# A change to a kernel

A Trainium2 kernel in raw Bass. Each change is traced through the code before it is run; then its result is given, and at the end why.

## The inputs

From the reference program:

~~~python
D_MODEL = 1024
BATCH = 1
SEQ = 512
DEPTH = 1
MIX_WIDTH = D_MODEL
POOL_WIDTH = D_MODEL // 4
POOL_WINDOWS = (2, 4, 8, 16)
POOL_GROUP = POOL_WIDTH // len(POOL_WINDOWS)
HEAD_DIM = 64
ATTN_WIDTH = MIX_WIDTH - POOL_WIDTH
N_HEADS = ATTN_WIDTH // HEAD_DIM
DILATED_CONFIGS = ((128, 1), (512, 4), (2048, 16))
BLOCK = 128
ROPE_THETA = 10000.0
IN_WIDTH = POOL_WIDTH + 3 * ATTN_WIDTH
_FF_RAW = -(-8 * D_MODEL // 3)
D_FF = ((_FF_RAW + 255) // 256) * 256
EPS = 1e-6
DEPTH_2 = 2
CHUNK = 64
N_MIXERS = 2
RET_HEADS = 4
RET_QK_DIM = 256
RET_V_DIM = 512
RET_IN = 2 * RET_HEADS * RET_QK_DIM + 2 * RET_HEADS * RET_V_DIM
SB_HEADS = 16
SB_HEAD_DIM = D_MODEL // SB_HEADS
SB_QBLOCK = 128
FFN_HIDDEN = -(-(8 * D_MODEL) // (3 * 256)) * 256
N_RET = (DEPTH_2 + 1) // 2
N_SB = DEPTH_2 // 2
_drawn_inputs = setup_inputs
def setup_inputs(seed=0):
    out = dict(first_inputs(seed))
    for name, value in second_inputs(seed + 1).items():
        if name != "x":
            out[name + "_2"] = value
    return out
def setup_inputs(seed=0):
    import zlib
    import numpy as np
    out = dict(_drawn_inputs(seed))
    spreads = {}
    factors = {'mix_norm_2': 3.348,
     'ffn_norm_2': 4.622,
     'ret_out_norm_2': 7.667,
     'sb_q_norm_2': 99.496,
     'sb_k_norm_2': 99.315}
    for name, (base, spread) in spreads.items():
        noise = np.random.default_rng([zlib.crc32(name.encode()), seed]).standard_normal(out[name].shape)
        drawn = base * np.exp(spread * noise) if base else spread * noise
        out[name] = __import__('jax').numpy.asarray(drawn.astype(out[name].dtype))
    for name, factor in factors.items():
        out[name] = (out[name] * factor).astype(out[name].dtype)
    return out
~~~

## The kernel

This version passes the check below. Parts that the changes do not touch are left out, as marked.

~~~python
from contextlib import ExitStack
import numpy as np
import concourse.bass as bass
from concourse import mybir
P = 128
T = 512
D = 1024
DC = D // P
FF = 2816
FC = FF // P
HALF = FC // 2
POOL_TILES = 2
PAIRS1 = 6
RET_H, RET_QT, RET_VT = 4, 2, 4
PAIRS3 = 8
TB = T // P
# ... lines 17 to 22 left out
U_POOL = 0
U_ATTN = U_POOL + POOL_TILES
# ... lines 25 to 40 left out
G_POOL = 8 * DC
# ... lines 42 to 45 left out
G_COLS = G_EPS + 1
WIDE = 1280
T_AT = [0, 512, 1024, 896]
# ... lines 49 to 51 left out
def s_width(block):
    return P * (block + 1)
class Unit:
    def __init__(self, first, i=0, step=0):
        assert step % 2 == 0
        self.s = first % 2
        self.m = i * (step // 2) + first // 2 if step else first // 2
        self.first = first
    def __add__(self, n):
        u = Unit(self.first + n)
        u.m = self.m + ((self.first + n) // 2 - self.first // 2)
        return u
    @property
    def index(self):
        return self.m * 2 + self.s
class Steps:
    def __init__(self, eng, sem):
        self.eng, self.sem, self.base, self.n, self.start = eng, sem, 0, 0, 0
    def at(self, index, per, but=0):
        self.n = 0
        self.base = index * per + (self.start - but)
    def end(self, count=None):
        self.start += self.n if count is None else count
        self.base, self.n = self.start, 0
    def done(self, ins):
        ins.then_inc(self.sem, 1)
        self.n += 1
    def wait(self, back=0):
        self.eng.wait_ge(self.sem, self.base + self.n - back)
def build(nc, ins, out_t):
    ctx = ExitStack()
    with ctx:
# ... lines 84 to 87 left out
        def sem(name):
            return ctx.enter_context(nc.semaphore(name))
        X = sb("X", [P, DC, T])
        HH = sb("HH", [P, DC, T], F32R)
        HL = sb("HL", [P, DC, T], F32R)
        RAW = [sb(f"RAW{s}", [P, HALF, P]) for s in range(2)]
        WH = [sb(f"WH{s}", [P, HALF, P], F32R) for s in range(2)]
        WL = [sb(f"WL{s}", [P, HALF, P], F32R) for s in range(2)]
        RB = sb("RB", [P, T])
        ACC = sb("ACC", [P, T])
        SQ = [sb(f"SQ{s}", [P, T]) for s in range(2)]
        GAINS = sb("GAINS", [P, G_COLS])
        RBT = sb("RBT", [P, TB])
        IDENT = sb("IDENT", [P, P])
        MEAN = sb("MEAN", [P, P])
        def scratch(tensors):
            with ExitStack() as stack:
                return [alloc(stack, *t) for t in tensors]
        MH, ML, G1, SG, U1, HD, F = scratch([
# ... lines 107 to 117 stand in the diff
        M2H, M2L, CS2, SN2, DECAY, QT2, KT2, SC2, VT2, O2, SG2, TA, TC = scratch([
            ("M2H", [P, RET_H * RET_VT, T], F32R), ("M2L", [P, RET_H * RET_VT, T], F32R), ("CS2", [P, T]),
            ("SN2", [P, T]), ("DECAY", [P, T]), ("QT2", [P, RET_QT, T]), ("KT2", [P, RET_QT, T]), ("SC2", [P, WIDE]),
            ("VT2", [P, TB, T]), ("O2", [P, RET_VT, T]), ("SG2", [P, RET_VT, T]), ("TA", [P, T]), ("TC", [P, T])])
        (M3H, M3L, QT3, KT3, VZ3, QS, V3, RQ, ZS, LG, SP, SPH, SPL, MASK, TRI32, LATER, ALL, HEADMEAN) = scratch([
            ("M3H", [P, DC, T], F32R), ("M3L", [P, DC, T], F32R), ("QT3", [P, 2, T]), ("KT3", [P, 2, T]),
            ("VZ3", [P, 2, 2, TB, P]), ("QS", [P, 2, T]), ("V3", [P, T]), ("RQ", [P, 2, T]), ("ZS", [P, 2, WIDE]),
            ("LG", [P, 2, WIDE]), ("SP", [P, 2, WIDE]), ("SPH", [P, 2, WIDE], F32R), ("SPL", [P, 2, WIDE], F32R),
# ... lines 126 to 132 stand in the diff
        s_raw = [sem(f"raw_landed{s}") for s in range(2)]
        s_hi = sem("weights_hi")
        s_lo = sem("weights_lo")
        s_hi_used = sem("weights_hi_used")
        s_unit = sem("unit_done")
# ... lines 138 to 159 left out
        s_m_hi = sem("mixed_hi")
        s_m = sem("mixed_ready")
# ... lines 162 to 165 left out
        def wait_unit(eng, u):
            eng.wait_ge(s_unit, u.index + 1)
        def split_hi(act, u, chunks):
            if not chunks:
                return
            act.wait_ge(s_raw[u.s], u.m * 16 + 16)
            if not (isinstance(u.m, int) and u.index < 2):
                act.wait_ge(s_hi_used, u.index - 1)
            act.copy(WH[u.s][:, 0:chunks, :], RAW[u.s][:, 0:chunks, :]).then_inc(s_hi, 1)
        def use_unit(pe, u, bank, chunks, xh, xl, k0=0, start=True, stop=True, before=None):
            if before is not None:
# ... lines 177 to 188 stand in the diff
                               stop=(stop and c == chunks - 1))
            mm.then_inc(s_unit, 1)
        def start_unit(pe, u, bank, chunks, xh, xl, before, k0=0, start=True):
            wh, wl = WH[u.s], WL[u.s]
            pe.wait_ge(s_hi, u.index + 1)
            pe.wait_ge(s_lo, u.index + 1)
            for c in range(chunks - 1):
                before(k0 + c)
                pe.matmul(bank, wh[:, c, :], xh[:, k0 + c, :], start=(start and c == 0), stop=False)
                pe.matmul(bank, wh[:, c, :], xl[:, k0 + c, :], start=False, stop=False)
                pe.matmul(bank, wl[:, c, :], xh[:, k0 + c, :], start=False, stop=False)
        def finish_unit(pe, u, bank, chunks, xh, xl, before, k0=0, stop=True):
            wh, wl, c = WH[u.s], WL[u.s], chunks - 1
            before(k0 + c)
            pe.matmul(bank, wh[:, c, :], xh[:, k0 + c, :], start=False, stop=False)
            pe.matmul(bank, wh[:, c, :], xl[:, k0 + c, :], start=False, stop=False).then_inc(s_hi_used, 1)
# ... lines 205 to 212 stand in the diff
        a_v = sem("a_v_ready")
        a_scores = sem("a_scores_ready")
        a_mask_start = sem("a_masking_started")
# ... lines 216 to 221 stand in the diff
        a_pt_dve = sem("a_probs_copied_vector")
        a_pv = sem("a_values_summed")
        a_zero = sem("a_zeroed")
        p_u = sem("p_u_ready")
        p_d = sem("p_differences_ready")
        p_y = sem("p_products_ready")
        p_yt = sem("p_scaled")
        p_hi = sem("p_hi")
        p_m = sem("p_ready")
        r_tab = sem("r_tables_landed")
        r_dec = sem("r_decay_landed")
        r_cs = sem("r_tables_scaled")
        r_qk = sem("r_qk_ready")
        r_taken = sem("r_bank_taken")
        r_sc = sem("r_scores_ready")
        r_w = sem("r_scores_weighted")
# ... lines 238 to 275 left out
        def _(sp):
            def load_unit(u, source, chunks):
                if not (isinstance(u.m, int) and u.index < 2):
                    sp.wait_ge(s_lo, u.index - 1)
                sp.dma_start(RAW[u.s][:, 0:chunks, :], source).then_inc(s_raw[u.s], 16)
            sp.dma_start(GAINS[:], ins["gains"]).then_inc(s_gains, 16)
            at = {False: 0, True: 0}
# ... lines 283 to 302 left out
        def _(pool):
            def split_lo(u, chunks):
                pool.wait_ge(s_hi, u.index + 1)
                if not (isinstance(u.m, int) and u.index < 2):
                    pool.wait_ge(s_unit, u.index - 1)
# ... lines 308 to 314 stand in the diff
            def scale_f(n):
                pool.wait_ge(s_rb, n + 1)
                for c in range(1, DC):
                    pool.tensor_tensor(F[:, c, :], F[:, c, :], RB[:], ALU.mult).then_inc(s_f, 1)
# ... lines 319 to 322 left out
            for count, chunks in stretches:
# ... lines 324 to 332 left out
                if first == U_SB + 2:
                    pool.wait_ge(s_unit, U_SB)
# ... lines 335 to 340 left out
        def _(pe):
# ... lines 342 to 346 left out
            def ready_h_and_mean(which, n):
                def before(k):
                    pe.wait_ge(s_squared, 8 * n + k + 1)
                    pe.matmul(B[7][:], MEAN[:], SQ[k % 2][:], start=(k == 0), stop=(k == DC - 1),
                              skip_group_check=True).then_inc(s_sq_used, 1)
                    pe.wait_ge(s_h, 8 * which + k + 1)
                return before
            def ffn(f, u0, before, n=None):
                def pair(i, before=None):
                    if before is None:
                        pe.wait_ge(s_gate, i + FC * f)
# ... lines 358 to 360 left out
                    if before is None:
                        pe.wait_ge(s_up, i + FC * f)
# ... lines 363 to 366 left out
            def outputs(o, u0, per, chunks, xh, xl, before, started=False):
                def two(i, before=None):
                    for b in range(2):
                        if before is None:
                            pe.wait_ge(s_taken, i * 2 + (8 * o + b - 1))
                        for q in range(per):
                            use_unit(pe, Unit(u0 + per * b + q, i, 2 * per), B[b][:], chunks, xh, xl,
                                     k0=chunks * q, start=(q == 0), stop=(q == per - 1),
                                     before=before if b == 0 else None)
                if started:
                    for b in range(2):
                        finish_unit(pe, Unit(u0 + b), B[b][:], chunks, xh, xl, before)
                else:
                    two(0, before)
                with pe.Fori(1, DC // 2) as i:
                    two(i)
            def ready_m1(k):
                if k >= POOL_TILES:
# ... lines 385 to 481 stand in the diff
            use_unit(pe, Unit(0), B[0][:], DC, HH, HL, before=ready_h(0))
            pe.wait_ge(s_const, 16 * N_CONST)
# ... lines 484 to 492 stand in the diff
                attn_stage((i * 2 + 3, i + 1), 1, i * 2 + 2, 0)
            attn_stage(None, None, PAIRS1 - 1, 1)
            outputs(0, U_OUT1, 1, DC, M1H, M1L, ready_m1, started=True)
            mean_of_sum(1)
            ffn(0, U_FFN1, ready_h_and_mean(1, 2))
            pe.wait_ge(s_gate, FC)
            outputs(1, U_DOWN1, 2, HALF, MH, ML, lambda k: pe.wait_ge(s_m, M_BASE[1] + k + 1))
# ... lines 500 to 503 left out
            def ret_head(h, first):
# ... lines 505 to 508 left out
                def project_v(n):
                    u = unit(n)
                    pe.wait_ge(s_hi, u.index + 1)
                    pe.wait_ge(s_lo, u.index + 1)
                    for k in range(2):
# ... lines 514 to 516 left out
                        wh, wl = (w[u.s][:, RET_VT * k:RET_VT * (k + 1), :] for w in (WH, WL))
                        for tb in range(TB):
                            xh, xl = (x[:, c, P * tb:P * tb + P] for x in (HH, HL))
                            pe.matmul(B[tb][:], xh, wh, start=(c == 0), stop=False)
                            mm = pe.matmul(B[tb][:], xl, wh, start=False, stop=False)
                            if k == 1 and tb == TB - 1:
                                mm.then_inc(s_hi_used, 1)
                            mm = pe.matmul(B[tb][:], xh, wl, start=False, stop=(c == DC - 1))
                    mm.then_inc(s_unit, 1)
                def values(d, bank):
                    for sb_ in range(TB):
                        mm = pe.matmul(B[bank][:, P * sb_:T], VT2[:, sb_, P * d:P * d + P],
                                       SC2[:, T_AT[sb_]:T_AT[sb_] + t_width(sb_)], start=(sb_ == 0),
                                       stop=(sb_ == TB - 1))
                    mm.then_inc(r_pv, 1)
# ... lines 532 to 543 left out
                if first:
                    pe.wait_ge(s_rb, 4 + 1)
                    for tb in range(TB):
                        mm = pe.transpose(B[7][:, P * tb:P * tb + P], RB[:, P * tb:P * tb + P], IDENT[:])
# ... lines 548 to 557 left out
                for sb_, bank, at in ((0, 4, 0), (1, 5, 0), (3, 5, 384), (2, 6, 0)):
                    w = t_width(sb_)
                    for c in range(RET_QT):
                        mm = pe.matmul(B[bank][:, at:at + w], KT2[:, c, P * sb_:P * sb_ + P], QT2[:, c, P * sb_:T],
# ... lines 562 to 587 left out
            def start_out(b):
                if b == 0:
                    pe.wait_ge(b_vs, PAIRS3)
                else:
                    pe.wait_ge(b_v, 2 * PAIRS3)
                start_unit(pe, Unit(U_OUT3 + b), B[b][:], DC, M3H, M3L, ready_m3)
            def stick_stage(j, jp, a, ap):
# ... lines 595 to 597 left out
                def z(h):
# ... lines 599 to 605 left out
                    for sb_, bank, at in ((0, 2, 0), (1, 3, 0), (3, 3, 384), (2, 4, 0)):
                        w = t_width(sb_)
                        mm = pe.matmul(B[bank][:, at:at + w], KT3[r, ap, P * sb_:P * sb_ + P],
# ... lines 609 to 632 left out
                def values(h, a, ap):
                    hd = a * 2 + h
                    pe.wait_ge(b_w, hd + 1)
                    if h == 0:
                        pe.wait_ge(b_v, a * 2 + 2)
                        if not (isinstance(a, int) and a == 0):
                            pe.wait_ge(s_m, a + M_BASE[4])
                    for sb_ in range(TB):
                        w = t_width(sb_)
                        mm = pe.matmul(B[7][:, P * sb_:T], VZ3[:, ap, h, sb_, :],
                                       ZS[:, h, T_AT[sb_]:T_AT[sb_] + w], start=(h == 0 and sb_ == 0),
                                       stop=(h == 1 and sb_ == TB - 1), skip_group_check=True)
                    mm.then_inc(b_pv, 1)
# ... lines 646 to 683 left out
                if j is not None:
                    pe.wait_ge(b_vs, jj + 1)
                    pe.wait_ge(b_qs, jj * 2 + 2)
                    for tb in range(TB):
                        mm = pe.transpose(B[1][:, P * tb:P * tb + P], V3[:, P * tb:P * tb + P], IDENT[:])
# ... lines 689 to 705 left out
        def _(act):
# ... lines 707 to 733 left out
            def outputs(o, n, u0, per, chunks, chunks_after, gain_post=None, gain_next=None):
                def two(i, after):
                    for b in range(2):
# ... lines 737 to 740 left out
                        if gain_post is not None:
                            act.wait_ge(s_unit, Unit(u0 + per * b + per - 1, i, 2 * per).index + 1)
# ... lines 743 to 765 left out
            for c in range(DC):
# ... lines 767 to 769 left out
                if c == 0:
                    split_hi(act, Unit(0), DC)
            split_hi(act, Unit(1), DC)
# ... lines 773 to 784 stand in the diff
                    act.wait_ge(a_negmax, hd + 1)
                    for tb in range(TB):
# ... lines 787 to 842 stand in the diff
                attn_stage((i * 2 + 3, i + 1), 1, i * 2 + 2, 0)
            attn_stage(None, None, PAIRS1 - 1, 1)
            outputs(0, 1, U_OUT1, 1, DC, DC, gain_post=G_POST1)
# ... lines 846 to 855 left out
            def ret_tail(h, splits):
                act.preload_act_table_set(LOG_EXP)
                act.wait_ge(r_mean, h + 1)
                act.activation(ACC[:], B[7][:], ACT.Ln, bias=EPSC, scale=D / (RET_VT * P)).then_inc(r_root, 1)
                act.wait_ge(r_root, h + 1)
                act.activation(ACC[:], ACC[:], ACT.Exp, scale=-0.5).then_inc(r_ro, 1)
                for d in range(RET_VT):
# ... lines 863 to 865 left out
                    act.copy(M2H[:, h * RET_VT + d, :], O2[:, d, :]).then_inc(s_m_hi, 1)
            def ret_head(h):
# ... lines 868 to 870 left out
                def copy_v(tb):
                    act.activation(VT2[:, tb, :], B[tb][:], ACT.Copy, scale=RBT[:, tb:tb + 1]).then_inc(r_v, 1)
# ... lines 873 to 922 left out
            def stick_stage(j, jp, a, ap):
# ... lines 924 to 947 left out
                def mixed_hi(a):
                    act.wait_ge(b_pv, a * 2 + 2)
                    act.copy(M3H[:, a, :], B[7][:]).then_inc(s_m_hi, 1)
# ... lines 951 to 1009 left out
        def _(dve):
            steps = Steps(dve, s_dve)
# ... lines 1012 to 1038 left out
            def outputs(o, n, u0, per, post, which=None, g=None):
                def two(i):
                    for b in range(2):
                        c = i * 2 + b
                        if not post:
                            wait_unit(dve, Unit(u0 + per * b + per - 1, i, 2 * per))
# ... lines 1045 to 1054 left out
            def after_post(base, which, g):
                for c in range(DC + 1):
                    if c < DC:
                        if c == 0:
                            dve.tensor_tensor(F[:, c, :], F[:, c, :], RB[:], ALU.mult).then_inc(s_f0, 1)
# ... lines 1060 to 1066 left out
            zero_sum(0)
            dve.wait_ge(s_gains, 16)
            for c in range(DC):
                dve.wait_ge(s_x_in[c // 2], 16)
# ... lines 1071 to 1077 stand in the diff
                dve.tensor_tensor(UP[:, t, pad:], B[t][:], RB[:], ALU.mult).then_inc(p_u, 1)
            for tab in (CS1, SN1):
# ... lines 1080 to 1123 stand in the diff
                    dve.wait_ge(a_masked, hd * 4 + 4)
                    dve.tensor_scalar(NM[:, h, :], MX[:, h, :], -0.125, None, ALU.mult).then_inc(a_negmax, 1)
# ... lines 1126 to 1171 stand in the diff
                ins.then_inc(PSTEP, 1)
                pn[0] += 1
                dve.wait_ge(PSTEP, pn[0])
            def doubled(dst, src, by, rows=slice(0, P)):
                pstep(dve.tensor_tensor(dst[rows, pad:], src[rows, pad:], src[rows, pad - by:pad + T - by], ALU.add))
            dve.wait_ge(p_u, 2)
            def pools(t):
                doubled(WA, UP[:, t, :], 1)
                doubled(WB, WA, 2)
                if t:
                    doubled(WA, WB, 4)
                    doubled(WB, WA, 8)
# ... lines 1184 to 1200 stand in the diff
            rnorm(2)
            ffn(0, U_FFN1)
            outputs(1, 3, U_DOWN1, 2, True)
            rnorm(3)
# ... lines 1205 to 1207 left out
            dve.tensor_tensor(CS2[:], CS2[:], RB[:], ALU.mult).then_inc(r_cs, 1)
            dve.tensor_tensor(SN2[:], SN2[:], RB[:], ALU.mult).then_inc(r_cs, 1)
            dve.wait_ge(r_cs, 2)
            RET_STEPS = 2 * 3 + RET_VT
            def ret_tail(h):
                dve.wait_ge(r_ro, h + 1)
                for d in range(RET_VT):
# ... lines 1215 to 1219 left out
                    steps.wait()
                    dve.tensor_tensor(O2[:, d, :], O2[:, d, :], SG2[:, d, :], ALU.mult).then_inc(r_p, 1)
# ... lines 1222 to 1224 left out
            def ret_head(h):
# ... lines 1226 to 1229 left out
                def rotate(n, dst):
                    x1, x2 = (B[b][:] for b in ((4, 5), (6, 0))[n])
                    wait_unit(dve, unit(4 + 2 * n))
                    steps.done(dve.tensor_tensor(TA[:], x1, CS2[:], ALU.mult))
                    steps.done(dve.tensor_tensor(dst[:, 1, :], x1, SN2[:], ALU.mult))
                    wait_unit(dve, unit(5 + 2 * n))
                    steps.done(dve.tensor_tensor(TC[:], x2, SN2[:], ALU.mult))
                    steps.wait()
                    dve.tensor_tensor(dst[:, 0, :], TA[:], TC[:], ALU.subtract).then_inc(r_qk, 1)
                    dve.wait_ge(r_qk, h * 4 + 2 * n + 1)
                    dve.tensor_tensor(TA[:], x2, CS2[:], ALU.mult).then_inc(r_taken, 2)
                    dve.wait_ge(r_taken, h * TAKEN + (2 * n + 2))
                    dve.tensor_tensor(dst[:, 1, :], dst[:, 1, :], TA[:], ALU.add).then_inc(r_qk, 1)
                    dve.wait_ge(r_qk, h * 4 + 2 * n + 2)
                def scale(n, bank, dst, done):
# ... lines 1245 to 1289 left out
            def stick_stage(j, jp, a, ap):
# ... lines 1291 to 1359 left out
                if j is not None:
# ... lines 1361 to 1364 left out
                    dve.tensor_tensor(V3[:], B[0][:], RB[:], ALU.mult).then_inc(b_vs, 1)
# ... lines 1366 to 1376 left out
            stick_stage(None, None, PAIRS3 - 1, 1)
            outputs(4, 7, U_OUT3, 1, False, 5, G_FFN3)
            rnorm(7)
            ffn(2, U_FFN3)
            outputs(5, None, U_DOWN3, 2, False)
# ... lines 1382 to 1396 stand in the diff
    branches = ((dist >= 0) & (dist <= P)).astype(int)
    for dilation in (4, 16):
        branches += (dist >= 0) & (dist % dilation == 0)
    out["bias"] = np.where(branches > 0, 8.0 * np.log(np.maximum(branches, 1)), -1e30)
    gamma = 1.0 - 2.0 ** (-5.0 - np.arange(RET_H))
# ... lines 1402 to 1417 left out
    return np.stack(parts, axis=1).reshape(-1, *parts[0].shape[1:])
def layout(i):
# ... lines 1420 to 1425 left out
        tiles = ret[2 * nq + RET_VT * h:2 * nq + RET_VT * (h + 1)]
        ret_parts.append(tiles.reshape(RET_VT, P, DC // 2, 2, P).transpose(2, 1, 3, 0, 4).reshape(-1, P, DC, P))
        for base, per in ((0, RET_QT), (nq, RET_QT), (2 * nq + nv, RET_VT)):
# ... lines 1429 to 1447 left out
    w_pool = np.zeros((P, POOL_TILES, P), np.float32)
# ... lines 1449 to 1458 left out
def kernel(**inputs):
# ... lines 1460 to 1464 left out
    ins = {k.removeprefix("in_"): nc.dram_tensor(k, a.shape, mybir.dt.from_np(a.dtype), kind="ExternalInput").ap()
# ... lines 1466 to 1471 left out
~~~

## The check

Each version is built for the chip and then run in the instruction-level simulator with its race detector on. The run must end, and the outputs must be finite and agree with the reference within bounds. A version can fail by a data race, a semaphore race, a deadlock, NaN or inf, wrong values, a read of memory that it has not written, or a refusal by the build. The simulator fills memory that was never written with NaN and refuses most reads of bytes that still belong to an earlier tile.

## Change 1, to the kernel above

~~~diff
--- before.py
+++ after.py
@@ -107,11 +107,11 @@
             ("MH", [P, FC, T], F32R), ("ML", [P, FC, T], F32R), ("G1", [P, T]), ("SG", [P, T]),
             ("U1", [P, T]), ("HD", [P, T]), ("F", [P, DC, T])])
         pad = 16
-        (M1H, M1L, QT1, KT1, VZ1, QC, RT, PR, PT, BIAS, CS1, SN1, SWAP, V1, MX, NM, DEN, RD,
+        (M1H, M1L, QT1, KT1, VN1, QC, RT, PR, PT, BIAS, CS1, SN1, V1, MX, NM, DEN, RD,
          UP, WA, WB, INV, DF, YT, WPOOL) = scratch([
              ("M1H", [P, DC, T], F32R), ("M1L", [P, DC, T], F32R), ("QT1", [P, 2, T]), ("KT1", [P, 2, T]),
-             ("VZ1", [P, 2, 2, TB, P]), ("QC", [P, 2, T]), ("RT", [P, 2, T]), ("PR", [P, 2, WIDE]),
-             ("PT", [P, 2, WIDE]), ("BIAS", [P, T]), ("CS1", [P, T]), ("SN1", [P, T]), ("SWAP", [P, P]),
+             ("VN1", [P, 2, TB, P]), ("QC", [P, 2, T]), ("RT", [P, 2, T]), ("PR", [P, 2, WIDE]),
+             ("PT", [P, 2, WIDE]), ("BIAS", [P, T]), ("CS1", [P, T]), ("SN1", [P, T]),
              ("V1", [P, T]), ("MX", [P, 2, TB]), ("NM", [P, 2, TB]), ("DEN", [P, 2, TB]), ("RD", [P, 2, TB]),
              ("UP", [P, POOL_TILES, pad + T]), ("WA", [P, pad + T]), ("WB", [P, pad + T]),
              ("INV", [P, POOL_TILES, T]), ("DF", [P, POOL_TILES, T]), ("YT", [P, T]), ("WPOOL", [P, POOL_TILES, P])])
@@ -126,7 +126,7 @@
             ("MASK", [P, T]), ("TRI32", [P, 2 * P]), ("LATER", [P, P], F32R), ("ALL", [P, P], F32R),
             ("HEADMEAN", [P, P])])
         CONSTS = [(IDENT[:], "ident"), (MEAN[:], "mean"), (BIAS[:], "bias"), (CS1[:], "cos1"), (SN1[:], "sin1"),
-                  (SWAP[:], "swap"), (INV[:], "inv_counts"), (WPOOL[:], "w_pool")]
+                  (INV[:], "inv_counts"), (WPOOL[:], "w_pool")]
         N_CONST = len(CONSTS)
         SUMS = {0: 1, 1: 2, 3: 3, 5: 4, 6: 5, 7: 6}
         B = [ctx.enter_context(nc.psum_tensor(f"B{n}", [P, T], F32)) for n in range(8)]
@@ -177,12 +177,17 @@
                 start_unit(pe, u, bank, chunks, xh, xl, before, k0, start)
                 finish_unit(pe, u, bank, chunks, xh, xl, before, k0, stop)
                 return
-            wh, wl = WH[u.s], WL[u.s]
+            high_part(pe, u, bank, chunks, xh, xl, k0, start)
+            low_part(pe, u, bank, chunks, xh, k0, stop)
+        def high_part(pe, u, bank, chunks, xh, xl, k0=0, start=True):
+            wh = WH[u.s]
             pe.wait_ge(s_hi, u.index + 1)
             for c in range(chunks):
                 pe.matmul(bank, wh[:, c, :], xh[:, k0 + c, :], start=(start and c == 0), stop=False)
                 mm = pe.matmul(bank, wh[:, c, :], xl[:, k0 + c, :], start=False, stop=False)
             mm.then_inc(s_hi_used, 1)
+        def low_part(pe, u, bank, chunks, xh, k0=0, stop=True):
+            wl = WL[u.s]
             pe.wait_ge(s_lo, u.index + 1)
             for c in range(chunks):
                 mm = pe.matmul(bank, wl[:, c, :], xh[:, k0 + c, :], start=False,
@@ -205,8 +210,9 @@
             pe.matmul(bank, wl[:, c, :], xh[:, k0 + c, :], start=False, stop=stop).then_inc(s_unit, 1)
         block = ctx.enter_context(nc.Block())
         M_BASE = [0, PAIRS1, PAIRS1 + FC, PAIRS1 + FC + 16, PAIRS1 + 2 * FC + 16, PAIRS1 + 2 * FC + 16 + PAIRS3]
-        a_copied = sem("a_qk_copied")
-        a_swapped = sem("a_qk_swapped")
+        a_cos = sem("a_qk_times_cosine")
+        a_swapped = sem("a_qk_halves_swapped")
+        a_sin = sem("a_qk_times_sine")
         a_qk = sem("a_qk_ready")
         a_vs = sem("a_v_scaled")
         a_vt = sem("a_v_turned")
@@ -216,6 +222,7 @@
         a_masked = sem("a_scores_masked")
         a_negmax = sem("a_negmax_ready")
         a_exp = sem("a_exp_done")
+        a_recip = sem("a_reciprocal_ready")
         a_probs = sem("a_probs_ready")
         a_turned = sem("a_probs_turned")
         a_pt_act = sem("a_probs_copied_scalar")
@@ -308,7 +315,6 @@
                 pool.tensor_tensor(WL[u.s][:, 0:chunks, :], RAW[u.s][:, 0:chunks, :],
                                    WH[u.s][:, 0:chunks, :].bitcast(F32), ALU.subtract).then_inc(s_lo, 1)
             pool.memset(RB[:], 0.0).then_inc(s_warm, 1)
-            pool.memset(VZ1[:], 0.0).then_inc(a_zero, 1)
             pool.memset(UP[:], 0.0).then_inc(a_zero, 1)
             pool.memset(WA[:], 0.0).then_inc(a_zero, 1)
             pool.memset(WB[:], 0.0).then_inc(a_zero, 1)
@@ -385,97 +391,102 @@
                     pe.wait_ge(s_m, k - POOL_TILES + 1)
             def start_out(b):
                 if b == 0:
-                    pe.wait_ge(a_v, 2 * PAIRS1)
+                    pe.wait_ge(a_vs, PAIRS1)
                 else:
-                    pe.wait_ge(a_qk, 2 * PAIRS1)
+                    pe.wait_ge(a_v, PAIRS1)
                 start_unit(pe, Unit(U_OUT1 + b), B[b][:], DC, M1H, M1L, ready_m1)
+            def pool_product(t):
+                pe.wait_ge(p_d, t + 1)
+                if t:
+                    pe.wait_ge(p_yt, t)
+                pe.matmul(B[7][:], WPOOL[:, t, :], DF[:, t, :], start=True, stop=True).then_inc(p_y, 1)
             def attn_stage(j, jp, a, ap):
                 u = None if j is None else Unit(U_ATTN + 3 * jp, j[1], 6)
                 jj = None if j is None else j[0]
-                def scores(h):
-                    hd = a * 2 + h
+                first = isinstance(jj, int) and jj == 0
+                first_a = isinstance(a, int) and a == 0
+                def scores():
                     pe.wait_ge(a_qk, a * 2 + 2)
-                    if not (isinstance(a, int) and a * 2 + h == 0):
-                        pe.wait_ge(a_masked, hd * 4)
+                    if not first_a:
+                        pe.wait_ge(a_pt_act, a * 2)
+                        pe.wait_ge(a_pt_dve, a * 4)
+                    for h, tb, bank, at in ((0, 1, 4, 0), (1, 3, 5, 0), (0, 3, 2, 0), (1, 2, 6, 0), (0, 2, 3, 0),
+                                            (1, 1, 4, 256), (0, 0, 3, 384), (1, 0, 6, 384)):
+                        w = s_width(tb)
+                        r = slice(64 * h, 64 * h + 64)
+                        pe.matmul(B[bank][:, at:at + w], QT1[r, ap, P * tb:P * tb + P], KT1[r, ap, 0:w],
+                                  start=True, stop=True).then_inc(a_scores, 1)
+                def turn(h):
+                    hd = a * 2 + h
+                    pe.wait_ge(a_probs, hd * 4 + 4)
+                    if h == 0:
+                        pe.wait_ge(a_masked, a * 8 + 8)
+                    else:
                         pe.wait_ge(a_pt_dve, hd * 2)
-                    r = slice(64 * h, 64 * h + 64)
-                    for tb, (bank, at) in ((3, (2, 0)), (2, (3, 0)), (0, (3, 384)), (1, (4, 0))):
-                        w = s_width(tb)
-                        mm = pe.matmul(B[bank][:, at:at + w], QT1[r, ap, P * tb:P * tb + P], KT1[r, ap, 0:w],
-                                       start=True, stop=True)
-                    mm.then_inc(a_scores, 1)
-                def turn(h):
-                    hd = a * 2 + h
-                    pe.wait_ge(a_probs, hd * 4 + 4)
-                    if isinstance(a, int) and a * 2 + h == 0:
-                        pe.wait_ge(p_yt, POOL_TILES)
-                    else:
-                        pe.wait_ge(a_pt_act, hd)
-                        pe.wait_ge(a_pt_dve, hd * 2)
-                    for blocks in (((0, 5, 0),), ((1, 6, 0), (3, 6, 384)), ((2, 4, 256),)):
+                    full, rest = ((2, 3), (5, 6))[h]
+                    for blocks in (((0, full, 0),), ((1, rest, 0), (3, rest, 384)), ((2, 4, 256 * h),)):
                         for sb_, bank, at in blocks:
                             for tb in range(sb_, TB):
                                 col = S_AT[tb] + P * sb_
                                 o = at + P * (tb - sb_)
                                 mm = pe.transpose(B[bank][:, o:o + P], PR[:, h, col:col + P], IDENT[:])
                         mm.then_inc(a_turned, 1)
-                def values(h, a, ap):
-                    hd = a * 2 + h
-                    pe.wait_ge(a_pt_act, hd + 1)
-                    pe.wait_ge(a_pt_dve, hd * 2 + 2)
-                    if h == 0:
-                        pe.wait_ge(a_v, a * 2 + 2)
-                        if not (isinstance(a, int) and a == 0):
-                            pe.wait_ge(s_m, a)
+                def values(a, ap):
+                    pe.wait_ge(a_pt_act, a * 2 + 2)
+                    pe.wait_ge(a_pt_dve, a * 4 + 4)
+                    pe.wait_ge(a_v, a + 1)
+                    if isinstance(a, int) and a == 0:
+                        pe.wait_ge(p_yt, POOL_TILES)
+                    else:
+                        pe.wait_ge(s_m, a)
                     for sb_ in range(TB):
                         w = t_width(sb_)
-                        mm = pe.matmul(B[7][:, P * sb_:T], VZ1[:, ap, h, sb_, :],
-                                       PT[:, h, T_AT[sb_]:T_AT[sb_] + w], start=(h == 0 and sb_ == 0),
-                                       stop=(h == 1 and sb_ == TB - 1), skip_group_check=True)
+                        for h in range(2):
+                            mm = pe.matmul(B[7][64 * h:64 * h + 64, P * sb_:T], VN1[:, ap, sb_, 64 * h:64 * h + 64],
+                                           PT[:, h, T_AT[sb_]:T_AT[sb_] + w], start=(sb_ == 0),
+                                           stop=(sb_ == TB - 1), skip_group_check=True)
                     mm.then_inc(a_pv, 1)
-                def swap(n):
-                    pe.wait_ge(a_copied, jj * 2 + n + 1)
-                    pe.matmul(B[n][:], SWAP[:], QC[:, n, :], start=True, stop=True).then_inc(a_swapped, 1)
-                first = isinstance(jj, int) and jj == 0
-                if a is not None:
-                    scores(0)
+                def turn_v():
+                    pe.wait_ge(a_vs, a + 1)
+                    pe.wait_ge(a_qk, a * 2 + 2)
+                    for tb in range(TB):
+                        mm = pe.transpose(B[1][:, P * tb:P * tb + P], V1[:, P * tb:P * tb + P], IDENT[:])
+                    mm.then_inc(a_vt, 1)
+                if a is not None:
+                    scores()
+                    turn_v()
                 if j is not None:
                     if not first:
-                        pe.wait_ge(a_v, jj * 2)
+                        pe.wait_ge(a_vs, jj)
                     else:
                         pe.wait_ge(p_u, 1)
                     use_unit(pe, u, B[0][:], DC, HH, HL)
                 if a is not None:
-                    if not (isinstance(a, int) and a == 0):
-                        values(1, a - 1, 1 - ap)
+                    if first_a:
+                        pool_product(0)
+                    else:
+                        values(a - 1, 1 - ap)
                     if j is None:
                         start_out(0)
-                    turn(0)
+                        turn(0)
+                        start_out(1)
+                        turn(1)
+                        values(a, ap)
                 if j is not None:
                     if not first:
-                        pe.wait_ge(a_qk, jj * 2)
+                        pe.wait_ge(a_v, jj)
                     else:
                         pe.wait_ge(p_u, 2)
                     use_unit(pe, u + 1, B[1][:], DC, HH, HL)
-                    swap(0)
-                if a is not None:
-                    scores(1)
-                    if j is None:
-                        start_out(1)
-                    values(0, a, ap)
-                if j is not None:
-                    swap(1)
+                    if a is not None:
+                        turn(0)
                     pe.wait_ge(a_qk, jj * 2 + 1)
-                    use_unit(pe, u + 2, B[0][:], DC, HH, HL)
-                if a is not None:
-                    turn(1)
-                if j is not None:
-                    pe.wait_ge(a_vs, jj + 1)
-                    for tb in range(TB):
-                        mm = pe.transpose(B[0][:, P * tb:P * tb + P], V1[:, P * tb:P * tb + P], IDENT[:])
-                    mm.then_inc(a_vt, 1)
-                elif a is not None:
-                    values(1, a, ap)
+                    high_part(pe, u + 2, B[0][:], DC, HH, HL)
+                    if a is not None:
+                        turn(1)
+                    low_part(pe, u + 2, B[0][:], DC, HH)
+                    if first_a:
+                        pool_product(1)
             pe.wait_ge(s_warm, 1)
             for _ in range(5):
                 pe.matmul(B[7][:], RB[:, 0:P], RB[:], start=True, stop=True)
@@ -484,9 +495,6 @@
             mean_of_sum(0)
             use_unit(pe, Unit(1), B[1][:], DC, HH, HL)
             attn_stage((0, 0), 0, None, None)
-            for t in range(POOL_TILES):
-                pe.wait_ge(p_d, t + 1)
-                pe.matmul(B[5 + t][:], WPOOL[:, t, :], DF[:, t, :], start=True, stop=True).then_inc(p_y, 1)
             attn_stage((1, 0), 1, 0, 0)
             with pe.Fori(0, PAIRS1 // 2 - 1) as i:
                 attn_stage((i * 2 + 2, i + 1), 0, i * 2 + 1, 1)
@@ -773,12 +781,20 @@
             root(0)
             split_hi(act, Unit(2), DC)
             split_hi(act, Unit(3), DC)
+            def pool_scale(t):
+                act.wait_ge(p_y, t + 1)
+                if t:
+                    act.wait_ge(p_m, t)
+                act.activation(YT[:], B[7][:], ACT.Copy, scale=GAINS[:, G_POOL + t:G_POOL + t + 1])\
+                   .then_inc(p_yt, 1)
+                act.wait_ge(p_yt, t + 1)
+                act.copy(M1H[:, t, :], YT[:]).then_inc(p_hi, 1)
             def attn_stage(j, jp, a, ap):
                 u = None if j is None else Unit(U_ATTN + 3 * jp, j[1], 6)
                 jj = None if j is None else j[0]
-                first = isinstance(jj, int) and jj == 0
+                first_a = isinstance(a, int) and a == 0
                 def mixed_hi(a):
-                    act.wait_ge(a_pv, a * 2 + 2)
+                    act.wait_ge(a_pv, a + 1)
                     act.copy(M1H[:, a + POOL_TILES, :], B[7][:]).then_inc(s_m_hi, 1)
                 def exps(h):
                     hd = a * 2 + h
@@ -787,56 +803,49 @@
                         p = PR[:, h, S_AT[tb]:S_AT[tb] + s_width(tb)]
                         act.activation(p, p, ACT.Exp, bias=NM[:, h, tb:tb + 1], scale=0.125,
                                        accum_out=DEN[:, h, tb:tb + 1]).then_inc(a_exp, 1)
-                def copy_qk(n):
-                    act.wait_ge(s_unit, (u + n).index + 1)
-                    if not first:
-                        act.wait_ge(a_qk, jj * 2 + n - 1)
-                    act.copy(QC[:, n, :], B[n][:]).then_inc(a_copied, 1)
+                def swap_halves(n):
+                    act.wait_ge(a_cos, jj * 2 + n + 1)
+                    for q in range(4):
+                        o = q ^ 1
+                        act.copy(QC[32 * o:32 * o + 32, n, :], B[n][32 * q:32 * q + 32, :]).then_inc(a_swapped, 1)
                 def copy_probs(h):
                     hd = a * 2 + h
                     act.wait_ge(a_turned, hd * 3 + 2)
-                    if not (isinstance(a, int) and a == 0):
-                        act.wait_ge(a_pv, hd - 1)
-                    act.copy(PT[:, h, 512:1024], B[6][:]).then_inc(a_pt_act, 1)
-                if a is not None:
+                    if not first_a:
+                        act.wait_ge(a_pv, a)
+                    act.copy(PT[:, h, 512:1024], B[(3, 6)[h]][:]).then_inc(a_pt_act, 1)
+                def copy_v():
+                    act.wait_ge(a_vt, a + 1)
+                    if not (isinstance(a, int) and a < 2):
+                        act.wait_ge(a_pv, a - 1)
+                    act.copy(VN1[:, ap, :, :], B[1][:].rearrange("p (t d) -> p t d", t=TB)).then_inc(a_v, 1)
+                if a is not None:
+                    copy_v()
                     exps(0)
                 if j is not None:
                     split_hi(act, u + 2, DC)
-                    copy_qk(0)
-                if a is not None:
-                    if not (isinstance(a, int) and a == 0):
-                        mixed_hi(a - 1)
+                if a is not None:
+                    exps(1)
+                if j is not None:
+                    swap_halves(0)
+                if first_a:
+                    pool_scale(0)
+                elif a is not None:
+                    mixed_hi(a - 1)
+                if j is not None:
+                    split_hi(act, u + 3, DC)
+                    swap_halves(1)
+                if a is not None:
                     copy_probs(0)
                 if j is not None:
-                    split_hi(act, u + 3, DC)
-                    copy_qk(1)
-                if a is not None:
-                    exps(1)
-                if j is not None:
                     split_hi(act, u + 4, DC)
                 if a is not None:
                     copy_probs(1)
-                if j is not None:
-                    act.wait_ge(a_vt, jj + 1)
-                    if first:
-                        act.wait_ge(a_zero, 1)
-                    if not (isinstance(jj, int) and jj < 2):
-                        act.wait_ge(a_pv, jj * 2 - 2)
-                    for h in range(2):
-                        act.copy(VZ1[:, jp, h, :, 64 * h:64 * h + 64],
-                                 B[0][:].rearrange("p (t d) -> p t d", t=TB)[:, :, 64 * h:64 * h + 64])\
-                           .then_inc(a_v, 1)
-                elif a is not None:
-                    mixed_hi(a)
+                    if j is None:
+                        mixed_hi(a)
+                if first_a:
+                    pool_scale(1)
             attn_stage((0, 0), 0, None, None)
-            for t in range(POOL_TILES):
-                act.wait_ge(p_y, t + 1)
-                if t:
-                    act.wait_ge(p_m, t)
-                act.activation(YT[:], B[5 + t][:], ACT.Copy, scale=GAINS[:, G_POOL + t:G_POOL + t + 1])\
-                   .then_inc(p_yt, 1)
-                act.wait_ge(p_yt, t + 1)
-                act.copy(M1H[:, t, :], YT[:]).then_inc(p_hi, 1)
             attn_stage((1, 0), 1, 0, 0)
             with act.Fori(0, PAIRS1 // 2 - 1) as i:
                 attn_stage((i * 2 + 2, i + 1), 0, i * 2 + 1, 1)
@@ -1071,7 +1080,7 @@
                 add_square(0, c, c % 2)
                 input_lo(0, c, G_MIX1)
             rnorm(0)
-            dve.wait_ge(a_zero, 4)
+            dve.wait_ge(a_zero, 3)
             dve.wait_ge(s_const, 16 * N_CONST)
             for t in range(POOL_TILES):
                 dve.wait_ge(s_unit, t + 1)
@@ -1080,44 +1089,43 @@
                 steps.done(dve.tensor_tensor(tab[:], tab[:], RB[:], ALU.mult))
             steps.wait()
             steps.end()
-            def attn_project(j, jp):
-                jj = j[0]
-                u = Unit(U_ATTN + 3 * jp, j[1], 6)
-                def rotate(n):
-                    dve.wait_ge(a_copied, jj * 2 + n + 1)
+            def attn_stage(j, jp, a, ap, pools=(None, None)):
+                u = None if j is None else Unit(U_ATTN + 3 * jp, j[1], 6)
+                jj = None if j is None else j[0]
+                first_a = isinstance(a, int) and a == 0
+                def times_cos(n):
+                    wait_unit(dve, u + n)
                     if not (isinstance(jj, int) and jj * 2 + n == 0):
                         dve.wait_ge(a_qk, jj * 2 + n)
-                    steps.done(dve.tensor_tensor(RT[:, 0, :], QC[:, n, :], CS1[:], ALU.mult))
-                    yield
-                    dve.wait_ge(a_swapped, jj * 2 + n + 1)
-                    steps.done(dve.tensor_tensor(RT[:, 1, :], B[n][:], SN1[:], ALU.mult))
-                    steps.wait()
+                    dve.tensor_tensor(RT[:, 0, :], B[n][:], CS1[:], ALU.mult).then_inc(a_cos, 1)
+                def rotate(n):
+                    dve.wait_ge(a_swapped, jj * 8 + 4 * n + 4)
+                    dve.tensor_tensor(RT[:, 1, :], QC[:, n, :], SN1[:], ALU.mult).then_inc(a_sin, 1)
+                    dve.wait_ge(a_sin, jj * 2 + n + 1)
                     if not (isinstance(jj, int) and jj < 2):
-                        dve.wait_ge(a_scores, jj * 2 - 2)
+                        dve.wait_ge(a_scores, jj * 8 - 8)
                     dve.tensor_tensor((QT1, KT1)[n][:, jp, :], RT[:, 0, :], RT[:, 1, :], ALU.add).then_inc(a_qk, 1)
-                    yield
                 def scale_v():
                     wait_unit(dve, u + 2)
                     if not (isinstance(jj, int) and jj == 0):
                         dve.wait_ge(a_vt, jj)
                     dve.tensor_tensor(V1[:], B[0][:], RB[:], ALU.mult).then_inc(a_vs, 1)
-                return rotate, scale_v
-            ATT_STEPS, PROJ_STEPS = 2, 4
-            def attn_stage(j, jp, a, ap, between=()):
-                if a is not None:
-                    steps.at(a, ATT_STEPS + PROJ_STEPS)
-                between = iter(between)
                 def mixed_lo(a):
                     dve.wait_ge(s_m_hi, a + 1)
                     dst = a + POOL_TILES
                     dve.tensor_tensor(M1L[:, dst, :], B[7][:], M1H[:, dst, :].bitcast(F32),
                                       ALU.subtract).then_inc(s_m, 1)
+                def pool_lo(t):
+                    dve.wait_ge(p_hi, t + 1)
+                    dve.tensor_tensor(M1L[:, t, :], YT[:], M1H[:, t, :].bitcast(F32), ALU.subtract).then_inc(p_m, 1)
                 def mask(h):
                     hd = a * 2 + h
-                    dve.wait_ge(a_scores, hd + 1)
-                    dve.sem_inc(a_mask_start, 1)
-                    for tb, bank, at in ((3, 2, 0), (2, 3, 0), (0, 3, 384), (1, 4, 0)):
+                    full, rest = ((2, 3), (5, 6))[h]
+                    for n, (tb, bank, at) in enumerate(((3, full, 0), (2, rest, 0), (0, rest, 384), (1, 4, 256 * h))):
                         w = s_width(tb)
+                        if h == 0 and n < 2:
+                            dve.wait_ge(a_scores, a * 8 + (8 if n else 3))
+                            dve.sem_inc(a_mask_start, 1)
                         dve.tensor_tensor_reduce(PR[:, h, S_AT[tb]:S_AT[tb] + w], B[bank][:, at:at + w],
                                                  BIAS[:, T - w:T], 1.0, -3.0e38, ALU.add, ALU.max,
                                                  MX[:, h, tb:tb + 1]).then_inc(a_masked, 1)
@@ -1126,46 +1134,51 @@
                 def normalise(h):
                     hd = a * 2 + h
                     dve.wait_ge(a_exp, hd * 4 + 4)
-                    steps.done(dve.reciprocal(RD[:, h, :], DEN[:, h, :]))
-                    steps.wait()
+                    dve.reciprocal(RD[:, h, :], DEN[:, h, :]).then_inc(a_recip, 1)
+                    dve.wait_ge(a_recip, hd + 1)
                     for tb in range(TB):
                         p = PR[:, h, S_AT[tb]:S_AT[tb] + s_width(tb)]
                         dve.tensor_scalar(p, p, RD[:, h, tb:tb + 1], None, ALU.mult).then_inc(a_probs, 1)
                 def copy_probs(h):
                     hd = a * 2 + h
-                    if not (isinstance(a, int) and a == 0):
-                        dve.wait_ge(a_pv, hd - 1)
+                    if not first_a:
+                        dve.wait_ge(a_pv, a)
                     dve.wait_ge(a_turned, hd * 3 + 1)
-                    dve.tensor_copy(PT[:, h, 0:512], B[5][:]).then_inc(a_pt_dve, 1)
+                    dve.tensor_copy(PT[:, h, 0:512], B[(2, 5)[h]][:]).then_inc(a_pt_dve, 1)
                     dve.wait_ge(a_turned, hd * 3 + 3)
-                    dve.tensor_copy(PT[:, h, 1024:1280], B[4][:, 256:512]).then_inc(a_pt_dve, 1)
-                if j is not None:
-                    rotate, scale_v = attn_project(j, jp)
-                    rq, rk = rotate(0), rotate(1)
+                    dve.tensor_copy(PT[:, h, 1024:1280], B[4][:, 256 * h:256 * h + 256]).then_inc(a_pt_dve, 1)
                 if a is not None:
                     mask(0)
+                    mask(1)
                     normalise(0)
                 if j is not None:
-                    next(between, lambda: None)()
-                    next(rq)
-                    next(between, lambda: None)()
-                if a is not None:
-                    if not (isinstance(a, int) and a == 0):
+                    times_cos(0)
+                if a is not None:
+                    normalise(1)
+                if j is not None:
+                    rotate(0)
+                    if pools[0] is not None:
+                        pools[0]()
+                if a is not None:
+                    if first_a:
+                        pool_lo(0)
+                    else:
                         mixed_lo(a - 1)
+                if j is not None:
+                    times_cos(1)
+                if a is not None:
                     copy_probs(0)
                 if j is not None:
-                    next(rq)
-                if a is not None:
-                    mask(1)
-                    normalise(1)
-                if j is not None:
-                    next(rk)
-                    next(rk)
+                    rotate(1)
+                    if pools[1] is not None:
+                        pools[1]()
                     scale_v()
                 if a is not None:
                     copy_probs(1)
                     if j is None:
                         mixed_lo(a)
+                if first_a:
+                    pool_lo(1)
             PSTEP = sem("pool_steps")
             pn = [0]
             def pstep(ins):
@@ -1184,17 +1197,12 @@
                 for r, w in ((slice(0, 64), WA), (slice(64, P), WB)):
                     pstep(dve.tensor_tensor(DF[r, t, :], w[r, pad:], INV[r, t, :], ALU.mult))
                 dve.tensor_tensor(DF[:, t, :], DF[:, t, :], UP[:, t, pad:], ALU.subtract).then_inc(p_d, 1)
-            attn_stage((0, 0), 0, None, None, between=(lambda: pools(0), lambda: pools(1)))
-            steps.end()
-            for t in range(POOL_TILES):
-                dve.wait_ge(p_hi, t + 1)
-                dve.tensor_tensor(M1L[:, t, :], YT[:], M1H[:, t, :].bitcast(F32), ALU.subtract).then_inc(p_m, 1)
-            attn_stage((1, 0), 1, 0, 0)
+            attn_stage((0, 0), 0, None, None, pools=(lambda: pools(0), None))
+            attn_stage((1, 0), 1, 0, 0, pools=(None, lambda: pools(1)))
             with dve.Fori(0, PAIRS1 // 2 - 1) as i:
                 attn_stage((i * 2 + 2, i + 1), 0, i * 2 + 1, 1)
                 attn_stage((i * 2 + 3, i + 1), 1, i * 2 + 2, 0)
             attn_stage(None, None, PAIRS1 - 1, 1)
-            steps.end(PAIRS1 * ATT_STEPS + (PAIRS1 - 1) * PROJ_STEPS)
             outputs(0, 1, U_OUT1, 1, True)
             rnorm(1)
             after_post(0, 1, G_FFN1)
@@ -1382,15 +1390,11 @@
 def tables():
     p, t = np.arange(P)[:, None], np.arange(T)[None, :]
     out = {"ident": np.eye(P), "mean": np.full((P, P), 1.0 / D)}
-    swap = np.zeros((P, P))
-    for m in range(P):
-        swap[m ^ 32, m] = 1.0 if m & 32 else -1.0
-    out["swap"] = swap
     def angles(half, index):
         freqs = np.power(np.float32(10000.0), (-(np.arange(half) / half)).astype(np.float32)).astype(np.float32)
         return (t.astype(np.float32) * freqs[index]).astype(np.float32).astype(np.float64)
     a1 = angles(32, p % 32)
-    out["cos1"], out["sin1"] = np.cos(a1), np.sin(a1)
+    out["cos1"], out["sin1"] = np.cos(a1), np.where(p & 32, 1.0, -1.0) * np.sin(a1)
     a2 = angles(P, p)
     out["cos2"], out["sin2"] = np.cos(a2), np.sin(a2)
     dist = T - P + p - t
~~~

### Trace

1. The diff, in order.
 - Scratch: VZ1 becomes VN1 `[P, 2, TB, P]`; SWAP goes, also from CONSTS.
 - `use_unit` is divided into `high_part` and `low_part`.
 - Semaphores a_cos, a_sin and a_recip come in; a_copied goes.
 - Pool: the VZ1 memset goes.
 - PE: all 8 scores at once in banks 2 to 6; turned probabilities in banks 2/3, 5/6 and 4; values into halves of bank 7; pool products into bank 7; V transposed into bank 1.
 - ACT: `pool_scale`, `swap_halves`, `copy_v`, new bank choices.
 - DVE: `times_cos`, `rotate`, `pool_lo`, `mask`, `normalise`; `steps` calls dropped.
 - Tables: the sign moves into sin1.

2. Space and constants. VN1 takes 4096 bytes per partition against 8192, and SWAP's 512 bytes go, so nothing grows. N_CONST is `len(CONSTS)`, so both s_const waits follow it. a_zero now has three increments (UP, WA, WB) and DVE waits for 3. The ACT wait on a_zero went with the VZ1 memset. `copy_v` writes all of VN1[:, ap] before `values` reads it.

3. Rotation. The old swap matrix gave row m the value of row m^32 with sign + where m & 32. The four copies `QC[32*o...] <- B[n][32*q...]` with o = q ^ 1 place the same rows, and `np.where(p & 32, 1.0, -1.0)` carries the sign. Each copy covers one quadrant. a_swapped gains 8 per pair, and `jj * 8 + 4 * n + 4` is 4, 8, 12, 16. ACT reads B[n] only after a_cos, so DVE and ACT never share that bank. RT and QC reuse is held by the a_qk wait in `times_cos`. Values and order agree.

4. Scores. Bank 4 takes h=0, tb=1 in columns 0:256 and, five places later, h=1, tb=1 in 256:512. These are different row tiles in one bank. Could they write together? The Trainium skill's page on TensorE states that matmuls start and end in program order, and its PSUM page warns about row tiles in one bank. Four matmuls stand between the two, among them (1,3), (0,3), (1,2), (0,2), so the earlier write has four predecessors' distance. Banks 3 and 6 hold one head each. DVE starts on bank 2 at a_scores >= 8a+3, the third matmul, `(0, 3, 2, 0)`; later scores go to 6, 3, 4, 3, 6. The other masks wait for 8a+8.

5. Reuse of banks 2 to 6. `scores` waits for a_pt_act >= 2a and a_pt_dve >= 4a, all copies of the previous pair. turn(0) waits for a_masked >= 8a+8. turn(1) writes bank 4 columns 256:512 only after a_pt_dve >= 4a+2, when DVE has left columns 0:256. a_turned grows by 6 per pair, matching hd*3. For a=5 the numbers are 10, 20, 48 and 22.

6. Banks 0 and 1. turn_v writes B1 after a_qk >= 2a+2, which follows both reads of K. Unit u+1 writes B1 after a_v >= jj, and copy_v(a) is increment a+1 = jj. Unit u waits for a_vs >= jj. Unit u+2 waits for a_qk >= 2jj+1. VN1 reuse: copy_v waits for a_pv >= a-1, which is values(a-2) done. QT1/KT1 reuse: a_scores >= 8jj-8. All close.

7. Deadlock, middle stage. PE: scores, turn_v, u, values(a-1), u+1, turn(0), high u+2, turn(1), low u+2. ACT reaches exps(1) after split_hi(u+2), which of PE's work in this stage needs only u's high part. DVE reaches copy_probs(0) without u+2, so turn(1) gets its 4a+2. split_hi(u+4) needs high u+2, issued before turn(1). Last stage: start_out(0) needs s_m >= 5, mixed_lo(4), which needs values(4), issued just before. No cycle.

8. Values. Output partitions 0:64 and 64:128 are separate quadrant pairs, so each half's `start` clears only its own bits. sb_=0 covers all 512 columns first. Legal and correct.

9. Bank 7 at the start. pool_product(0) and (1) write B7 in the stage with a=0. ACT reads B7 in pool_scale(0) and (1), incrementing p_yt to 1 and 2. pool_product(1) waits for p_yt >= 1. Who orders pool_scale(1)'s read before the next write of B7? That write is values of pair 0, whose guard is `if isinstance(a, int) and a == 0: pe.wait_ge(p_yt, POOL_TILES)`.

10. Where values(0) is called. In the a=0 stage `first_a` takes `pool_product(0)` and j is not None, so `values` is not called. The next stage is the Fori's first, with a = i*2+1; it calls `values(a - 1, 1 - ap)`. There a-1 is a loop expression, not an int, so the guard takes `else: pe.wait_ge(s_m, a)`, that is s_m >= 0 at i=0. The final call sites give 4 and 5. The p_yt >= 2 wait is emitted nowhere, and the old one in `turn` is removed.

11. Could another wait carry the order? At i=0 PE waits for a_qk >= 4, a_pt_act >= 2, a_pt_dve >= 4, a_vs >= 2, a_v >= 1 and s_hi >= 9. On ACT, copy_probs(1) gives a_pt_act = 2, and `if first_a: pool_scale(1)` stands after it. s_hi = 9 is split_hi(u+3) of that stage, earlier too. copy_v(0) is earlier. The DVE increments named all precede `pool_lo(1)`. None implies that pool_scale(1) has read B7.

12. One path remains: s_lo >= 9 from Pool. `split_lo` waits only for s_hi and s_unit. If the left-out Pool loop holds unit 8 on a_mask_start of pair 1, DVE would have passed pool_lo(1), hence p_hi = 2 and p_yt = 2, and the order would exist. Those lines are left out. Nothing printed supplies it.

13. Remaining places. M1L tiles 0 and 1 have no wait of their own in ready_m1, but mixed_lo increments come later on DVE's FIFO queue. a_recip counts hd+1. The `steps` totals drop both the increments and the matching end(). PT reuse waits for a_pv >= a. Nothing else found.

14. Weighing. The only fault is step 10: PE's values(0) overwrites bank 7 while ACT's pool_scale(1) may still read it. In time, eight score matmuls, four transposes and a unit lie between, so the numbers would probably be right, but a detector that works from ordering should report it. The doubt is the unseen Pool gating. The forecast is a data race on B7 in the first trip of the loop.

Verdict before the run: it fails with a data race (chance of passing: 42 in 100).

### Result

The version failed with a data race.

~~~text
PsumBankConflict: PSUM bank conflict (core 0): PE WRITE(B4) and the earlier PE WRITE(B4) both use PSUM bank 4, partitions 0-31, and nothing orders them: the earlier instruction is PE instruction #127 and engine PE is only synchronized with PE instructions through #102. PSUM collision: two Tensor Engine matmuls from different row tiles (stationary operands at SBUF partitions 0 and 64, tiling mode 64x128) write the same PSUM bank quadrant (partitions 0-127 and 0-127) without ordering. The PE array runs different row tiles of one tiling mode concurrently; on trn2 this is NRT error 1004 (PSUM_COLLISION) at 4 or more fp32 columns per matmul and silently wrong sums at 1-2 columns.
Prior Instruction I-623 :  PE Matmult wait:S[a_qk_ready]>=2 out=[dt.float32@B4_set:[[512, 128], [1, 256]]] in=[dt.float32@KT1_set:[[1024, 64], [1, 256]], dt.float32@QT1_set+128:[[1024, 64], [1, 128]]] start_tensor_calc=True stop_tensor_calc=True tile_size=(64, 128) tile_position=(0, 0)  update:S[a_scores_ready]++1
Current Instruction I-628 :  PE Matmult out=[dt.float32@B4_set+256:[[512, 128], [1, 256]]] in=[dt.float32@KT1_set+65536:[[1024, 64], [1, 256]], dt.float32@QT1_set+65664:[[1024, 64], [1, 128]]] start_tensor_calc=True stop_tensor_calc=True tile_size=(64, 128) tile_position=(64, 0)  update:S[a_scores_ready]++1
~~~

## Trying a fix

The message names two PE writes of B4 without order: instruction #127 (I-623), row tile (0, 0), and I-628, row tile (64, 0), columns 256 on. They are entries `(0, 1, 4, 0)` and `(1, 1, 4, 256)`, first and sixth of eight in `scores`. The change put both heads there with no wait between; step 4's matmul distance is not order, and PE's synchronization ends at #102. The first entry raises a_scores to 8a+1, so PE must wait for that count before the sixth. The other score banks each serve one head. Keeping bank 4 leaves `mask` and `turn` unchanged. Separately, steps 9 and 10 hold: `values` for pair 0 gets a loop expression, so its p_yt wait is never emitted. It is made unconditional.

~~~diff
--- before.py
+++ after.py
@@ -415,4 +415,6 @@
                         w = s_width(tb)
                         r = slice(64 * h, 64 * h + 64)
+                        if h == 1 and tb == 1:
+                            pe.wait_ge(a_scores, a * 8 + 1)
                         pe.matmul(B[bank][:, at:at + w], QT1[r, ap, P * tb:P * tb + P], KT1[r, ap, 0:w],
                                   start=True, stop=True).then_inc(a_scores, 1)
@@ -436,7 +438,6 @@
                     pe.wait_ge(a_pt_dve, a * 4 + 4)
                     pe.wait_ge(a_v, a + 1)
-                    if isinstance(a, int) and a == 0:
-                        pe.wait_ge(p_yt, POOL_TILES)
-                    else:
+                    pe.wait_ge(p_yt, POOL_TILES)
+                    if not (isinstance(a, int) and a == 0):
                         pe.wait_ge(s_m, a)
                     for sb_ in range(TB):
~~~

The first B4 score must now complete before the sixth starts. Its increment is already issued, and the four uncounted ones follow it on PE, so neither a deadlock nor a semaphore race should arise. p_yt reaches 2 in the stage with a=0, before any `values` call needs it, and covers the last pool read of B7. No count or space changes. The left-out Pool gating and the half-bank value matmuls, which the run never reached, remain the main doubt. Chance of passing: 77 in 100.

The patched version passed the check.

The run confirms that a completion wait on `a_scores` cures the B4 fault; no chip was used. "PE must wait for that count" is too strong: any count from 8a+1 to 8a+5 would order the pair, and separate banks would need no order between them. The wait holds the sixth score, and PE's matmuls behind it, until the first is complete. The `p_yt` hunk was not tested alone. It may repeat an order that left-out Pool lines give.

## Why change 1 failed

The rule is on the Trainium skill's PSUM page: writes from different row tiles of one tiling mode into one bank and quadrant need synchronization. Disjoint columns do not exempt them. Before the change both heads used bank 4 as well, but head 1 began only after `pe.wait_ge(a_masked, hd * 4)`, which followed head 0's completed scores.

Harm on a chip is unclear (not run). The skill measured error 1004 for such collisions, but its TensorE page has matmuls start and end in program order, and a 512-column matmul of head 0 lies between these two.

The trace in hindsight. The verdict was right, but for another cause: step 10's B7 order decided it, while the run stopped on B4. Step 4 found the real pair and dismissed it with "the earlier write has four predecessors' distance". Distance is not synchronization. Step 13's "Nothing else found" and step 14's "The only fault is step 10" are false for the same reason.

Step 12 rested on left-out Pool lines and said so. The runs do not settle the B7 doubt: the first stopped earlier, and the patched version carries both hunks. Its unconditional `pe.wait_ge(p_yt, POOL_TILES)` makes values of pair 0 wait for the last pool read of B7 whatever Pool does.

To carry over. When a change moves matmuls that use only part of the operand partitions, or drops a wait between them, list the start partition of the operands and the bank of each. Any two from different row tiles of one tiling mode that write the same bank and quadrant need an order through completion between them, by a direct wait, through another engine or by an explicit drain, whatever their columns or distance in the stream.
